# A change to a kernel

A Trainium2 kernel in raw Bass. Each change is traced through the code before it is run; then its result is given, and at the end why.

## The inputs

From the reference program:

~~~python
D_MODEL = 2048
BATCH = 1
SEQ = 256
DEPTH = 1
N_ATTN_HEADS = 8
HEAD_DIM = 128
ATTN_WIDTH = N_ATTN_HEADS * HEAD_DIM
POOL_WIDTH = D_MODEL - ATTN_WIDTH
POOL_WINDOWS = (2, 4, 8, 16)
N_POOL_GROUPS = len(POOL_WINDOWS)
POOL_GROUP_DIM = POOL_WIDTH // N_POOL_GROUPS
MIX_WIDTH = ATTN_WIDTH + POOL_WIDTH
IN_PROJ_WIDTH = 3 * ATTN_WIDTH + POOL_WIDTH
MOBA_BLOCK = 256
MOBA_TOPK = 3
Q_CHUNK = 32
ROT_DIM = HEAD_DIM // 4
ROPE_THETA = 500000.0
D_FF = 5632
EPS = 1e-6
NEG_INF = -1e30
MAX_POS_OFFSET = 1024
kernel_name = "hymba_moba_pool_macaron_layer"
_drawn_inputs = setup_inputs
def setup_inputs(seed: int = 0) -> dict:
    key = jax.random.key(seed)
    ks = jax.random.split(key, 20)
    f32 = jnp.float32
    def normal(k, shape, fan_in):
        return jax.random.normal(k, shape, f32) * (fan_in ** -0.5)
    def gain(k, shape):
        return 1.0 + 0.02 * jax.random.normal(k, shape, f32)
    x = jax.random.normal(ks[0], (BATCH, SEQ, D_MODEL), f32)
    offsets = jax.random.randint(ks[1], (BATCH, 1), 0, MAX_POS_OFFSET, dtype=jnp.int32)
    positions = (jnp.arange(SEQ, dtype=jnp.int32)[None, :] + offsets).astype(jnp.int32)
    return {
        "x": x,
        "positions": positions,
        "norm_ffn1": gain(ks[2], (DEPTH, D_MODEL)),
        "w1_gate": normal(ks[3], (DEPTH, D_MODEL, D_FF), D_MODEL),
        "w1_up": normal(ks[4], (DEPTH, D_MODEL, D_FF), D_MODEL),
        "w1_down": normal(ks[5], (DEPTH, D_FF, D_MODEL), D_FF),
        "norm_mix": gain(ks[6], (DEPTH, D_MODEL)),
        "w_in": normal(ks[7], (DEPTH, D_MODEL, IN_PROJ_WIDTH), D_MODEL),
        "pool_w": normal(ks[8], (DEPTH, N_POOL_GROUPS, POOL_GROUP_DIM, POOL_GROUP_DIM), POOL_GROUP_DIM),
        "pool_scale": 1.0 + 0.1 * jax.random.normal(ks[9], (DEPTH, POOL_WIDTH), f32),
        "w_out": normal(ks[10], (DEPTH, MIX_WIDTH, D_MODEL), MIX_WIDTH),
        "norm_ffn2": gain(ks[11], (DEPTH, D_MODEL)),
        "w2_gate": normal(ks[12], (DEPTH, D_MODEL, D_FF), D_MODEL),
        "w2_up": normal(ks[13], (DEPTH, D_MODEL, D_FF), D_MODEL),
        "w2_down": normal(ks[14], (DEPTH, D_FF, D_MODEL), D_FF),
        "norm_final": gain(ks[15], (D_MODEL,)),
    }
def setup_inputs(seed=0):
    import zlib
    import numpy as np
    out = dict(_drawn_inputs(seed))
    spreads = {}
    factors = {'norm_ffn1': 6.471, 'norm_mix': 5.027, 'norm_ffn2': 8.0, 'norm_final': 2.747}
    for name, (base, spread) in spreads.items():
        noise = np.random.default_rng([zlib.crc32(name.encode()), seed]).standard_normal(out[name].shape)
        drawn = base * np.exp(spread * noise) if base else spread * noise
        out[name] = __import__('jax').numpy.asarray(drawn.astype(out[name].dtype))
    for name, factor in factors.items():
        out[name] = (out[name] * factor).astype(out[name].dtype)
    return out
~~~

## The kernel

This version passes the check below. Parts that the changes do not touch are left out, as marked.

~~~python
from contextlib import ExitStack
import numpy as np
import concourse.bass as bass
from concourse import mybir
F32 = mybir.dt.float32
F32R = mybir.dt.float32r
I32 = mybir.dt.int32
ALU = mybir.AluOpType
ACT = mybir.ActivationFunctionType
AX_X = mybir.AxisListType.X
P = 128
D = 2048
S = 256
FF = 5632
HEADS = 8
HD = 128
AW = HEADS * HD
WINDOWS = (2, 4, 8, 16)
GROUPS = len(WINDOWS)
ROT = HD // 4
THETA = 500000.0
EPS = 1e-6
MASKED = -1e30
SCALE = HD ** -0.5
KT = D // P
FT = FF // P
SB = 4
QCOLS = SB * P
GATE_SBS = FF // QCOLS
PIECE_K = 2
SB_PIECES = KT // PIECE_K
DOWN_PAIRS = KT // 2
DOWN_COLS = 2 * P
DOWN_CHUNKS = [(11 * a + b, n) for a in range(4) for b, n in ((0, 6), (6, 5))]
DOWN_PIECES = [(11 * a + b, n) for a in range(4) for b, n in ((0, 3), (3, 3), (6, 3), (9, 2))]
PAIR_PIECES = len(DOWN_PIECES)
RAW_SLOTS = 4
SPLIT_SLOTS = 4
TURN = 2 * RAW_SLOTS
PIECE = PIECE_K * QCOLS
FFN_TURNS = (2 * GATE_SBS * SB_PIECES + DOWN_PAIRS * PAIR_PIECES) // TURN
GATE_TURNS = 2 * GATE_SBS * SB_PIECES // TURN
MID_TURNS = 12
Q0, K0, Q1, K1, V0, V1, U0, U1, W0 = range(0, 72, 8)
MID_PIECES = MID_TURNS * TURN
HEAD_STEP = 3
SCORES_AT, TURN_AT, VALUES_AT = 36, 39, 43
POOL_HI_AT, POOL_LO_AT = 67, 68
W0_ORDER = (0, 1, 3, 2)
TWO_PI = 2 * np.pi
PI_A = 6.28125
PI_B = float(np.float32(np.round((TWO_PI - PI_A) * 2.0 ** 20) / 2.0 ** 20))
PI_C = float(np.float32(TWO_PI - PI_A - PI_B))
ROUND_MAGIC = 1.5 * 2.0 ** 23
PI_32 = float(np.nextafter(np.float32(np.pi), np.float32(0)))
def layer_kernel(nc, x, positions, norm_ffn1, w1_gate, w1_up, w1_down, norm_mix, w_in, pool_w,
                 pool_scale, w_out, norm_ffn2, w2_gate, w2_up, w2_down, norm_final,
                 c_ident, c_mask, c_ratio, c_freq, out):
    with ExitStack() as ctx:
        place = [(nc.sbuf_base + 31) // 32 * 32]
        def at(name, shape, dt, offset=None):
            size = 4
            for n in shape[1:]:
                size *= n
            if offset is None:
                offset = place[0]
                place[0] += (size + 31) // 32 * 32
            return nc.alloc_sbuf_tensor_at(name, shape, dt, offset=offset)
        xT = at("xT", [P, KT, S], F32)
# ... lines 70 to 72 left out
        h_at = place[0]
        h = at("h", [P, FT, 2 * S], F32R)
        h32 = at("h32", [P, FT, 2 * S], F32, h_at)
        raw = at("raw", [P, RAW_SLOTS, 2 * PIECE], F32)
# ... lines 77 to 82 left out
        ident = at("ident", [P, P], F32)
        gains = at("gains", [P, 4 * KT + 8], F32)
# ... lines 85 to 87 left out
        rows = at("rows", [P, 2, D], F32, h_at)
# ... lines 89 to 107 left out
        negmax = at("negmax", [P, 2, 2], F32)
        rowsum = at("rowsum", [P, 2, 2], F32)
        rowinv = at("rowinv", [P, 2, 2], F32)
        freq = at("freq", [ROT, 2], F32)
        assert place[0] <= h_at + FT * 2 * S * 4, place[0] - h_at
        place[0] = end
        gain_rows = at("gain_rows", [4 * KT + 8, P], F32, h_at + 16384)
        banks = ctx.enter_context(nc.psum_tensor("banks", [P, 8, 512], F32))
        def sem(name):
            return ctx.enter_context(nc.semaphore(name))
        const_landed = sem("const_landed")
        x_landed = [sem(f"x_landed{j}") for j in range(4)]
        mixconst_landed = sem("mixconst_landed")
        raw_landed = [sem(f"raw_landed{j}") for j in range(RAW_SLOTS)]
        hi_ready = sem("hi_ready")
        lo_ready = sem("lo_ready")
        piece_used = sem("piece_used")
        ones_ready = sem("ones_ready")
        gains_turned = sem("gains_turned")
        gains_ready = sem("gains_ready")
        x_turned = sem("x_turned")
        quad_read = sem("quad_read")
        x_updated = sem("x_updated")
        act_hi_ready = sem("act_hi_ready")
        act_ready = sem("act_ready")
        half_copied = sem("half_copied")
        gate_scaled = sem("gate_scaled")
        silu_ready = sem("silu_ready")
# ... lines 136 to 172 left out
        attn_ready = sem("attn_ready")
        final_turned = sem("final_turned")
        row_scaled_act = sem("row_scaled_act")
        row_scaled_dve = sem("row_scaled_dve")
        out_stored = sem("out_stored")
        ffns = [
            dict(gate=w1_gate, up=w1_up, down=w1_down, turn=0, sb=0, upd=4, act=0),
            dict(gate=w2_gate, up=w2_up, down=w2_down, turn=FFN_TURNS + MID_TURNS,
                 sb=2 * GATE_SBS + DOWN_PAIRS + 10, upd=4 + DOWN_PAIRS + 4, act=2 * KT),
        ]
        MID_TURN = FFN_TURNS
        MID_SB = 2 * GATE_SBS + DOWN_PAIRS
        MID_UPD = 4 + DOWN_PAIRS
        END_TURN = 2 * FFN_TURNS + MID_TURNS
        FINAL_UPD = 4 + 2 * DOWN_PAIRS + 4
        gain_of = lambda norm, k: gains[:, norm * KT + k:norm * KT + k + 1]
        block = ctx.enter_context(nc.Block())
        @block.sync
        def _(sp):
            def load(dst, src, turn, c, wait=True):
                if wait:
                    sp.wait_ge(lo_ready, turn * TURN + 2 * c - 2 * RAW_SLOTS + 2)
                sp.dma_start(dst, src).then_inc(raw_landed[c % RAW_SLOTS], 16)
            def load_wide(w, kc, col, turn, c, wait=True):
                load(raw[:, c % RAW_SLOTS, :].rearrange("p (t n) -> p t n", n=QCOLS),
                     w[kc * 4 * P:(kc + 1) * 4 * P, bass.ds(col, QCOLS)]
                     .rearrange("(t p) n -> p t n", p=P), turn, c, wait)
            def load_gate_up(f, i, first):
                turn = f["turn"] + 2 * i
                for c in range(8):
                    load_wide(f["gate"] if c < 4 else f["up"], c % 4, i * QCOLS, turn, c,
                              not (first and c < RAW_SLOTS))
            def load_down_two(f, i):
                turn = f["turn"] + GATE_TURNS + 4 * i
                for c in range(16):
                    k, n = DOWN_CHUNKS[c % 8]
                    load(raw[:, c % RAW_SLOTS, 0:n * DOWN_COLS]
                         .rearrange("p (t n) -> p t n", n=DOWN_COLS),
                         f["down"][k * P:(k + n) * P,
                                   bass.ds(i * 2 * DOWN_COLS + (c // 8) * DOWN_COLS, DOWN_COLS)]
                         .rearrange("(t p) n -> p t n", p=P), turn, c)
            for f in ffns:
                load_gate_up(f, 0, f["turn"] == 0)
                with sp.Fori(1, GATE_SBS) as i:
                    load_gate_up(f, i, False)
                with sp.Fori(0, DOWN_PAIRS // 2) as i:
                    load_down_two(f, i)
                if f["turn"] == 0:
                    for c in range(4 * MID_TURNS):
                        sb, kc = c // 4, c % 4
                        if c < 32:
                            col = (0, AW, QCOLS, AW + QCOLS, 2 * AW, 2 * AW + QCOLS,
                                   3 * AW + QCOLS, 3 * AW)[sb]
                            load_wide(w_in, kc, col, MID_TURN, c)
                        else:
                            load_wide(w_out, W0_ORDER[kc], (sb - 8) * QCOLS, MID_TURN, c)
            for j in range(4):
                sp.wait_ge(row_scaled_act, j + 1)
                sp.wait_ge(row_scaled_dve, j + 1)
                sp.dma_start(out[:, j * 512:(j + 1) * 512].rearrange("(t p) n -> p t n", p=P),
                             rows[:, :, j * 512:(j + 1) * 512]).then_inc(out_stored, 16)
            sp.wait_ge(out_stored, 4 * 16)
        @block.tensor
        def _(pe):
            def multiply(turn, p, bank, tiles, k_first, width, operand, last_tile):
                s = p % SPLIT_SLOTS
                pe.wait_ge(lo_ready, turn * TURN + p + 1)
                for b in range(width // P):
                    for j, k in enumerate(tiles):
# ... lines 242 to 245 left out
                        mm = pe.matmul(banks[:, bank + b, 0:S], w_lo[:, s, w],
                                       operand[:, k, 0:S], start=False, stop=last,
                                       skip_group_check=True)
                mm.then_inc(piece_used, 1)
            def multiply_sb(turn, p, quad, operand=None, act_from=None):
                n = p % SB_PIECES
                if act_from is not None:
                    pe.wait_ge(act_ready, act_from + PIECE_K * (n + 1))
                multiply(turn, p, 4 * quad, (PIECE_K * n, PIECE_K * n + 1), 0, QCOLS,
                         act if operand is None else operand, KT - 1)
            def sum_squares(norm, cols):
                pe.wait_ge(squares_taken, 8 * (norm + 1))
                pe.wait_ge(ones_ready, 1)
                b = 4
                if norm < 3:
                    for half in range(2):
                        mm = pe.matmul(banks[:, b, 0:S], ones[:, :],
                                       square_sum[:, half * S:(half + 1) * S],
                                       start=half == 0, stop=half == 1)
                if cols:
                    for t in range(2):
                        for half in range(2):
                            mm = pe.matmul(banks[:, b, S + t:S + t + 1],
                                           square_sum[:, half * S + t * P:half * S + (t + 1) * P],
                                           ones[:, 0:1], start=half == 0, stop=half == 1)
                mm.then_inc(sumsq_ready, 1)
            def gate_up(f, i, first):
                turn, m = f["turn"] + 2 * i, f["sb"] + 2 * i
                if f["turn"] or not first:
                    pe.wait_ge(quad_read, m - 1)
                for p in range(8):
                    multiply_sb(turn, p, 0, act_from=f["act"] if first else None)
                if first:
                    if f["turn"]:
                        pe.wait_ge(quad_read, m)
                    sum_squares(0 if f["turn"] == 0 else 2, False)
                    pe.wait_ge(meansq_ready, 1 if f["turn"] == 0 else 3)
                else:
                    pe.wait_ge(quad_read, m)
                for p in range(8, 16):
                    multiply_sb(turn, p, 1)
            def down_two(f, i):
                turn, m = f["turn"] + GATE_TURNS + 4 * i, f["sb"] + 2 * GATE_SBS + 2 * i
                hs = 0 if f["turn"] == 0 else GATE_SBS
                for p in range(2 * PAIR_PIECES):
                    quad = p // PAIR_PIECES
                    if p % PAIR_PIECES == 0:
                        pe.wait_ge(quad_read, m + quad - 1)
                    k, n = DOWN_PIECES[p % PAIR_PIECES]
                    if quad == 0:
                        pe.wait_ge(h_ready, hs + (k + n - 1) // SB + 1)
                    multiply(turn, p, 4 * quad, range(k, k + n), 0, DOWN_COLS, h, FT - 1)
            def multiply_rows(p, vb):
                n, s = p % SB_PIECES, p % SPLIT_SLOTS
                pe.wait_ge(lo_ready, MID_TURN * TURN + p + 1)
                for t in range(2):
                    bank = banks[:, 2 - 2 * vb + t, :]
                    hi, lo = slice(t * P, (t + 1) * P), slice(S + t * P, S + (t + 1) * P)
                    for j in range(PIECE_K):
# ... lines 305 to 308 left out
                        mm = pe.matmul(bank, act[:, k, hi], w_lo[:, s, w], start=False,
                                       stop=k == KT - 1)
                mm.then_inc(piece_used, 1)
            def head_scores(hd):
                if hd == 0:
                    pe.wait_ge(quad_read, MID_SB + 4)
                pe.wait_ge(qk_ready, 2 if hd < 4 else 4)
                if hd >= 2:
                    pe.wait_ge(scores_masked, hd - 1)
                for t in range(2):
                    mm = pe.matmul(banks[:, 4 + hd % 2, t * S:(t + 1) * S],
                                   qk[:, hd, t * P:(t + 1) * P], qk[:, HEADS + hd, :],
                                   start=True, stop=True)
                mm.then_inc(scores_ready, 1)
            def head_turn(hd):
                pe.wait_ge(probs_ready, hd + 1)
                if hd >= 1:
                    pe.wait_ge(probsT_ready, hd)
                for j, (q, k) in enumerate(((0, 0), (1, 0), (1, 1))):
                    mm = pe.transpose(banks[:, 6, j * P:(j + 1) * P],
                                      probs[:, hd % 2, q * S + k * P:q * S + (k + 1) * P],
                                      ident[:, :])
                mm.then_inc(probs_turned, 1)
            def head_values(hd):
                pe.wait_ge(probsT_ready, hd + 1)
                pe.wait_ge(v_ready, 2 if hd < 4 else 4)
                if hd >= 1:
                    pe.wait_ge(attn_ready, hd)
                d = slice(hd * HD, (hd + 1) * HD)
                pe.matmul(banks[:, 7, 0:S], v[:, 0, d], probsT[:, hd % 2, 0:S],
                          start=True, stop=False, skip_group_check=True)
                pe.matmul(banks[:, 7, P:S], v[:, 1, d], probsT[:, hd % 2, S:S + P],
                          start=False, stop=True, skip_group_check=True).then_inc(values_ready, 1)
            def mix_groups(gs, done, n):
                pe.wait_ge(done, n)
                pe.wait_ge(attn_ready, HEADS)
                if gs[0] == 0:
                    pe.wait_ge(pool_mix_ready, 4)
                for g in gs:
                    for db in range(2):
                        for c in range(2):
                            mm = pe.matmul(banks[:, 4 + 2 * (g % 2) + db, 0:S],
                                           pool_w_sb[:, g, c, db * P:(db + 1) * P],
                                           u[:, 2 * g + c, :], start=c == 0, stop=c == 1)
                        mm.then_inc(pool_mixed, 1)
            def middle():
                for p in range(MID_PIECES):
# ... lines 356 to 374 left out
                    else:
                        sb, n = (p - W0) // 8, p % 8
                        if n == 0:
                            pe.wait_ge(quad_read, MID_SB + 6 if sb == 0 else MID_SB + 5 + sb)
                        k = 4 * W0_ORDER[n // 2] + PIECE_K * (n % 2)
                        if sb == 0:
# ... lines 381 to 389 left out
                    if (p - VALUES_AT) % HEAD_STEP == 0 and 0 <= (p - VALUES_AT) // HEAD_STEP < HEADS:
                        head_values((p - VALUES_AT) // HEAD_STEP)
                    if p == POOL_HI_AT:
                        mix_groups((2, 3), pooled_hi_groups, 2)
                    if p == POOL_LO_AT:
                        mix_groups((0, 1), pooled_lo_groups, 2)
            pe.wait_ge(const_landed, 16 * 6)
            pe.transpose(banks[:, 7, 0:4 * KT + 8], gain_rows[:, :],
                         ident[0:4 * KT + 8, 0:4 * KT + 8]).then_inc(gains_turned, 1)
            pe.wait_ge(gains_ready, 1)
            for j in range(4):
                pe.wait_ge(x_landed[j], 16)
                for k in range(4 * j, 4 * j + 4):
                    for t in range(2):
                        mm = pe.transpose(banks[:, k // 2, (k % 2) * S + t * P:(k % 2) * S + (t + 1) * P],
                                          rows[:, t, k * P:(k + 1) * P], ident[:, :])
                mm.then_inc(x_turned, 1)
            pe.wait_ge(x_updated, 4)
            for f in ffns:
                gate_up(f, 0, True)
                with pe.Fori(1, GATE_SBS) as i:
                    gate_up(f, i, False)
                with pe.Fori(0, DOWN_PAIRS // 2) as i:
                    down_two(f, i)
                if f["turn"] == 0:
                    middle()
            pe.wait_ge(quad_read, ffns[1]["sb"] + 2 * GATE_SBS + DOWN_PAIRS)
            sum_squares(3, True)
            for j in range(4):
                pe.wait_ge(act_hi_ready, 3 * KT + 4 * j + 4)
                if j == 0:
                    pe.wait_ge(meansq_ready, 4)
                for t in range(2):
                    for k in range(4):
                        mm = pe.transpose(banks[:, 4 * t + j, k * P:(k + 1) * P],
                                          act32[:, 4 * j + k, t * P:(t + 1) * P], ident[:, :])
                mm.then_inc(final_turned, 1)
        @block.scalar
        def _(act_e):
            def round_piece(turn, p, n, width, fresh=False):
                s = p % SPLIT_SLOTS
                if p % 2 == 0:
                    act_e.wait_ge(raw_landed[(p // 2) % RAW_SLOTS], (turn + p // TURN + 1) * 16)
                if not (fresh and p < SPLIT_SLOTS):
                    act_e.wait_ge(piece_used, turn * TURN + p - SPLIT_SLOTS + 1)
                off, n = piece_span(p, n, width)
                act_e.activation(w_hi[:, s, 0:n], raw[:, (p // 2) % RAW_SLOTS, off:off + n],
                                 ACT.Copy).then_inc(hi_ready, 1)
            def copy_half(quad, tiles, dst, count):
                act_e.wait_ge(piece_used, count)
                act_e.activation(dst, banks[:, 4 * quad:4 * quad + tiles, S:2 * S],
                                 ACT.Copy).then_inc(half_copied, 1)
            def feed(norm, k, n, upd):
                act_e.wait_ge(x_updated, upd)
                for j in range(n):
                    if norm < 3:
                        act_e.activation(act[:, bass.ds(k + j, 1), 0:S], xT[:, bass.ds(k + j, 1), :],
                                         ACT.Copy, scale=gains[:, bass.ds(k + norm * KT + j, 1)])\
                             .then_inc(act_hi_ready, 1)
                    else:
                        act_e.activation(act32[:, bass.ds(k + j, 1), 0:S], xT[:, bass.ds(k + j, 1), :],
                                         ACT.Copy, scale=gains[:, bass.ds(k + norm * KT + j, 1)])\
                             .then_inc(act_hi_ready, 1)
            def square(k, done=None):
                if done is not None:
                    act_e.wait_ge(squares_taken, done)
                act_e.activation(squares[:, :].rearrange("p (a q) -> p a q", a=2),
                                 xT[:, bass.ds(k, 2), :], ACT.Square).then_inc(squares_ready, 1)
            def square_roots(norm):
                act_e.wait_ge(meansq_ready, norm + 1)
                if norm in COL_NORMS:
                    ins = act_e.activation(col_tmp[:, 0, :], r_col[:, :], ACT.Sqrt)
                if norm in ROW_NORMS:
                    ins = act_e.activation(squares[:, 0:S], r_row[:, :], ACT.Sqrt)
                ins.then_inc(roots_ready, 1)
            def gate_up(f, i, first):
                turn, m = f["turn"] + 2 * i, f["sb"] + 2 * i
                fi = (0 if f["turn"] == 0 else GATE_SBS) + i
                fresh = first and f["turn"] == 0
                for p in range(16):
                    if p == 14:
                        act_e.wait_ge(gate_scaled, fi + 1)
                    round_piece(turn, p, PIECE_K, QCOLS, fresh)
                    if fresh and p < 8 and p % 2 == 1:
                        j = p // 2
                        feed(0, 4 * j, 4, j + 1)
                        square(4 * j, 2 * j if j else None)
                        square(4 * j + 2, 2 * j + 1)
                    if first and f["turn"] and p in (3, 5):
                        w_update(3, p)
                    if not first and p == 3:
                        copy_half(1, SB, h32[:, bass.ds(SB * i - SB, SB), S:2 * S], turn * TURN)
                    if not first and p == 5:
                        round_h(SB * i - SB, fi)
                    if p == 11:
                        copy_half(0, SB, h32[:, bass.ds(SB * i, SB), 0:S], (turn + 1) * TURN)
                    if first and p == 11:
                        square_roots(0 if fresh else 2)
                    if p == 14:
                        silu(SB * i)
            def silu(k):
                act_e.activation(h32[:, bass.ds(k, SB), 0:S], h32[:, bass.ds(k, SB), 0:S],
                                 ACT.Silu).then_inc(silu_ready, 1)
            def round_h(k, n):
                act_e.wait_ge(product_ready, n)
                act_e.activation(h[:, bass.ds(k, SB), 0:S], h32[:, bass.ds(k, SB), S:2 * S],
                                 ACT.Copy).then_inc(h_hi_ready, 1)
            def pair_update(f, k, pair, count, step):
                norm = 1 if f["turn"] == 0 else 3
                if step == 0:
# ... lines 500 to 524 left out
            def w_update(sb, p):
                k = SB * sb
                if p == 3:
                    act_e.wait_ge(piece_used, MID_TURN * TURN + W0 + 8 * (sb + 1))
                    act_e.activation(act32[:, k:k + SB, S:2 * S],
                                     banks[:, 4 * (sb % 2):4 * (sb % 2) + SB, S:2 * S],
                                     ACT.Copy).then_inc(half_copied, 1)
                else:
                    feed(2, k, SB, MID_UPD + sb + 1)
                    square(k, 16 + 2 * sb)
                    square(k + 2, 16 + 2 * sb + 1)
            def middle():
                for p in range(MID_PIECES):
# ... lines 538 to 583 left out
                    if (p - TURN_AT - 4) % HEAD_STEP == 0 and 0 <= hd < HEADS:
# ... lines 585 to 587 left out
                        act_e.activation(probsT[:, hd % 2, :], banks[:, 6, 0:3 * P],
                                         ACT.Copy).then_inc(probsT_ready, 1)
                    hd = (p - VALUES_AT - 4) // HEAD_STEP
                    if (p - VALUES_AT - 4) % HEAD_STEP == 0 and 0 <= hd < HEADS:
                        act_e.wait_ge(values_ready, hd + 1)
                        act_e.activation(h[:, hd, 0:S], banks[:, 7, 0:S],
                                         ACT.Copy).then_inc(attn_hi_ready, 1)
                    if p in (POOL_HI_AT + 4, POOL_LO_AT + 4):
                        gs = (2, 3) if p == POOL_HI_AT + 4 else (0, 1)
# ... lines 597 to 599 left out
                                act_e.activation(h[:, HEADS + 2 * g + db, 0:S],
                                                 banks[:, 4 + 2 * (g % 2) + db, 0:S], ACT.Copy,
                                                 scale=gains[:, 4 * KT + 2 * g + db:4 * KT + 2 * g + db + 1])\
                                     .then_inc(pool_mix_hi, 1)
                    if p >= W0 + 8 and p % 8 in (3, 5):
                        w_update((p - W0) // 8 - 1, p % 8)
            act_e.dma_start(ident[:, :], c_ident).then_inc(const_landed, 16)
            for n, g in enumerate((norm_ffn1, norm_mix, norm_ffn2)):
                act_e.dma_start(gain_rows[n * KT:(n + 1) * KT, :],
                                g.rearrange("l (k p) -> (l k) p", p=P)).then_inc(const_landed, 16)
            act_e.dma_start(gain_rows[3 * KT:4 * KT, :],
                            norm_final.rearrange("(k p) -> k p", p=P)).then_inc(const_landed, 16)
            act_e.dma_start(gain_rows[4 * KT:4 * KT + 8, :],
                            pool_scale.rearrange("l (k p) -> (l k) p", p=P)).then_inc(const_landed, 16)
            for j in range(4):
                act_e.dma_start(rows[:, :, j * 512:(j + 1) * 512],
                                x[:, j * 512:(j + 1) * 512].rearrange("(t p) n -> p t n", p=P))\
                     .then_inc(x_landed[j], 16)
            act_e.wait_ge(gains_ready, 1)
            for f in ffns:
                gate_up(f, 0, True)
                with act_e.Fori(1, GATE_SBS) as i:
                    gate_up(f, i, False)
                down_two(f, 0, True)
                with act_e.Fori(1, DOWN_PAIRS // 2) as i:
# ... lines 625 to 632 left out
            for j in range(4):
                act_e.wait_ge(final_turned, j + 1)
                act_e.activation(rows[:, 0, j * 512:(j + 1) * 512], banks[:, j, :], ACT.Copy,
                                 scale=r_col[:, 0:1]).then_inc(row_scaled_act, 1)
        @block.vector
        def _(dve):
            def split_piece(turn, p, n, width):
                s = p % SPLIT_SLOTS
                dve.wait_ge(hi_ready, turn * TURN + p + 1)
                off, n = piece_span(p, n, width)
                dve.tensor_tensor(w_lo[:, s, 0:n], raw[:, (p // 2) % RAW_SLOTS, off:off + n],
                                  w_hi[:, s, 0:n].bitcast(F32), ALU.subtract)\
                   .then_inc(lo_ready, 1)
            def feed(norm, k, n, count):
                for j in range(n):
                    dve.wait_ge(act_hi_ready, count + j + 1)
                    dve.scalar_tensor_tensor(
                        act[:, bass.ds(k + j, 1), S:2 * S], xT[:, bass.ds(k + j, 1), :],
                        gains[:, bass.ds(k + norm * KT + j, 1)],
                        act[:, bass.ds(k + j, 1), 0:S].bitcast(F32),
                        ALU.mult, ALU.subtract).then_inc(act_ready, 1)
            def mean_square(norm):
                dve.wait_ge(sumsq_ready, norm + 1)
                if norm in COL_NORMS:
                    ins = dve.tensor_scalar(r_col[:, :], banks[:, 4, S:S + 2], 1.0 / D, EPS,
                                            ALU.mult, ALU.add)
                if norm in ROW_NORMS:
                    ins = dve.tensor_scalar(r_row[:, :], banks[:, 4, 0:S], 1.0 / D, EPS,
                                            ALU.mult, ALU.add)
                ins.then_inc(meansq_ready, 1)
            newton_steps = [0]
            def inverse_root(norm):
                def step(ins):
                    newton_steps[0] += 1
                    ins.then_inc(newton_step, 1)
                    dve.wait_ge(newton_step, newton_steps[0])
# ... lines 669 to 681 left out
            def across(row, n):
                return row.unsqueeze(1).to_broadcast([row.shape[0], n, S])
            def add_half(quad, dst, m, half):
                dve.wait_ge(half_copied, half)
                dve.tensor_tensor(dst, banks[:, 4 * quad:4 * quad + SB, 0:S], dst,
                                  ALU.add).then_inc(quad_read, 1)
                dve.wait_ge(quad_read, m)
            def gate_up(f, i, first):
                turn, m = f["turn"] + 2 * i, f["sb"] + 2 * i
                fi = (0 if f["turn"] == 0 else GATE_SBS) + i
                fresh = first and f["turn"] == 0
                norm = 0 if f["turn"] == 0 else 2
                for p in range(16):
                    split_piece(turn, p, PIECE_K, QCOLS)
                    if fresh and p in (1, 3, 5, 7):
                        feed(0, 4 * (p // 2), 4, 4 * (p // 2))
                    if first and f["turn"] and p in (3, 6):
                        w_update(3, p)
                    if not first and p == 3:
                        product(i, f, m)
                    if not first and p == 6:
                        split_h(SB * i - SB, fi)
                    if first and p == 10:
                        mean_square(norm)
                    if p == 11:
                        add_half(0, h32[:, bass.ds(SB * i, SB), 0:S], m + 1, m + 1)
                    if p == 12:
                        if first:
                            inverse_root(norm)
                        g = h32[:, bass.ds(SB * i, SB), 0:S]
                        dve.tensor_tensor(g, g, across(r_row[:, :], SB),
                                          ALU.mult).then_inc(gate_scaled, 1)
            def product(i, f, m):
                fi = (0 if f["turn"] == 0 else GATE_SBS) + i
                k = SB * i - SB
                up = h32[:, bass.ds(k, SB), S:2 * S]
                add_half(1, up, m, m)
                dve.tensor_tensor(up, up, across(r_row[:, :], SB), ALU.mult).then_inc(up_scaled, 1)
                dve.wait_ge(up_scaled, fi)
                dve.wait_ge(silu_ready, fi)
                dve.tensor_tensor(up, up, h32[:, bass.ds(k, SB), 0:S],
                                  ALU.mult).then_inc(product_ready, 1)
            def split_h(k, n):
                dve.wait_ge(h_hi_ready, n)
                dve.tensor_tensor(h[:, bass.ds(k, SB), S:2 * S], h32[:, bass.ds(k, SB), S:2 * S],
                                  h[:, bass.ds(k, SB), 0:S].bitcast(F32),
                                  ALU.subtract).then_inc(h_ready, 1)
            def update(quad, tiles, k, weight, m):
                dve.wait_ge(half_copied, m)
                xs = xT[:, bass.ds(k, tiles), :]
                dve.scalar_tensor_tensor(xs, banks[:, 4 * quad:4 * quad + tiles, 0:S], weight, xs,
                                         ALU.mult, ALU.add).then_inc(quad_read, 1)
                dve.wait_ge(quad_read, m)
                dve.tensor_tensor(xs, xs, act32[:, bass.ds(k, tiles), S:2 * S],
                                  ALU.add).then_inc(x_updated, 1)
            def pair_update(f, k, pair, quad, step):
                if step == 0:
                    update(quad, 2, k, 0.5, f["sb"] + 2 * GATE_SBS + pair + 1)
                elif f["turn"] == 0:
                    feed(1, k, 2, KT + k)
            def down_two(f, i, first):
                turn = f["turn"] + GATE_TURNS + 4 * i
                for p in range(2 * PAIR_PIECES):
                    split_piece(turn, p, DOWN_PIECES[p % PAIR_PIECES][1], DOWN_COLS)
                    if first and p == 3:
                        product(GATE_SBS, f, f["sb"] + 2 * GATE_SBS)
                    if first and p == 6:
                        split_h(FT - SB, (1 if f["turn"] == 0 else 2) * GATE_SBS)
                    if not first and p in (3, 6):
                        pair_update(f, 4 * i - 2, 2 * i - 1, 1, p == 6)
                    if p in (19, 22):
                        pair_update(f, 4 * i, 2 * i, 0, p == 22)
            def w_update(sb, p):
                if p == 3:
                    update(sb % 2, SB, SB * sb, 1.0, MID_SB + 6 + sb + 1)
                else:
                    feed(2, SB * sb, SB, 2 * KT + SB * sb)
# ... lines 759 to 761 left out
                def step(ins):
                    n[0] += 1
                    ins.then_inc(trig_step, 1)
                    dve.wait_ge(trig_step, n[0])
# ... lines 766 to 807 left out
                def step(ins):
                    n[0] += 1
                    ins.then_inc(window_step, 1)
                    dve.wait_ge(window_step, n[0])
# ... lines 812 to 826 left out
            def middle():
                for p in range(MID_PIECES):
# ... lines 829 to 878 left out
                    if (p - VALUES_AT - 5) % HEAD_STEP == 0 and 0 <= hd < HEADS:
                        dve.wait_ge(attn_hi_ready, hd + 1)
                        dve.tensor_tensor(h[:, hd, S:2 * S], banks[:, 7, 0:S],
                                          h[:, hd, 0:S].bitcast(F32),
                                          ALU.subtract).then_inc(attn_ready, 1)
                    if p in (POOL_HI_AT + 4, POOL_LO_AT + 4):
                        gs = (2, 3) if p == POOL_HI_AT + 4 else (0, 1)
                        for j, g in enumerate(gs):
                            for db in range(2):
                                k = HEADS + 2 * g + db
                                dve.wait_ge(pool_mix_hi, (4 if gs[0] == 0 else 0) + 2 * j + db + 1)
                                dve.scalar_tensor_tensor(
                                    h[:, k, S:2 * S], banks[:, 4 + 2 * (g % 2) + db, 0:S],
                                    gains[:, 4 * KT + 2 * g + db:4 * KT + 2 * g + db + 1],
                                    h[:, k, 0:S].bitcast(F32), ALU.mult,
                                    ALU.subtract).then_inc(pool_mix_ready, 1)
                    if p >= W0 + 8 and p % 8 in (3, 6):
                        w_update((p - W0) // 8 - 1, p % 8)
            dve.memset(ones[:, :], 1.0).then_inc(ones_ready, 1)
            dve.wait_ge(gains_turned, 1)
            dve.tensor_copy(gains[:, :], banks[:, 7, 0:4 * KT + 8]).then_inc(gains_ready, 1)
            for j in range(4):
                dve.wait_ge(x_turned, j + 1)
                dve.tensor_copy(xT[:, 4 * j:4 * j + 4, :].rearrange("p (b k) q -> p b (k q)", b=2),
                                banks[:, 2 * j:2 * j + 2, :]).then_inc(x_updated, 1)
            for f in ffns:
                gate_up(f, 0, True)
                with dve.Fori(1, GATE_SBS) as i:
                    gate_up(f, i, False)
                down_two(f, 0, True)
                with dve.Fori(1, DOWN_PAIRS // 2) as i:
# ... lines 910 to 915 left out
            for j in range(4):
                dve.wait_ge(final_turned, j + 1)
                dve.tensor_scalar(rows[:, 1, j * 512:(j + 1) * 512], banks[:, 4 + j, :],
                                  r_col[:, 1:2], None, ALU.mult).then_inc(row_scaled_dve, 1)
        @block.gpsimd
        def _(pool):
            def sum_squares(norm):
                for n in range(8):
                    pool.wait_ge(squares_ready, 8 * norm + n + 1)
                    if n == 0:
                        if norm:
                            pool.wait_ge(sumsq_ready, norm)
                        pool.tensor_copy(square_sum[:, :], squares[:, :]).then_inc(squares_taken, 1)
                    else:
                        pool.wait_ge(squares_taken, 8 * norm + n)
                        pool.tensor_tensor(square_sum[:, :], square_sum[:, :], squares[:, :],
                                           ALU.add).then_inc(squares_taken, 1)
            def far_windows():
                n = [0]
                def step(ins):
                    n[0] += 1
                    ins.then_inc(pool_step, 1)
                    pool.wait_ge(pool_step, n[0])
                for g in (3, 2):
                    own = u[:, 2 * g:2 * g + 2, :]
                    cur = own
                    for j in range(g + 1):
                        d = 2 ** j
                        nxt = window[:, j % 2, :, :]
                        pool.tensor_copy(nxt[:, :, 0:d], cur[:, :, 0:d])
                        step(pool.tensor_tensor(nxt[:, :, d:S], cur[:, :, d:S], cur[:, :, 0:S - d],
                                                ALU.add))
                        cur = nxt
                    step(pool.tensor_tensor(cur[:, :, 0:16], cur[:, :, 0:16],
                                            ratio[:, g, :].unsqueeze(1).to_broadcast([P, 2, 16]),
                                            ALU.mult))
                    step(pool.tensor_scalar(cur, cur, 1.0 / WINDOWS[g], None, ALU.mult))
                    pool.tensor_tensor(own, cur, own, ALU.subtract).then_inc(pooled_hi_groups, 1)
            for norm in range(4):
                sum_squares(norm)
                if norm == 1:
                    pool.wait_ge(qk_ready, 4)
                    pool.wait_ge(u_ready, 1)
                    far_windows()
TRIG_STEPS = 10
ROW_NORMS = (0, 1, 2)
COL_NORMS = (1, 3)
QK_TILES = (0, HEADS, SB, HEADS + SB)
def piece_span(p, n, width):
    first = (n if n * width == PIECE or n == 3 else 3) * width
    return (first if p % 2 else 0), n * width
_INS = ["x", "positions", "norm_ffn1", "w1_gate", "w1_up", "w1_down", "norm_mix", "w_in", "pool_w",
        "pool_scale", "w_out", "norm_ffn2", "w2_gate", "w2_up", "w2_down", "norm_final"]
_DROP_LEAD = {"x", "w1_gate", "w1_up", "w1_down", "w_in", "pool_w", "w_out", "w2_gate", "w2_up",
# ... lines 970 to 985 left out
def build(nc, args):
    layer_kernel(nc, **args)
def kernel(**inputs):
# ... lines 989 to 995 left out
    for name, a in named.items():
        arrays[f"in_{name}"] = a
        ap = nc.dram_tensor(f"in_{name}", a.shape, _mybir.dt.from_np(a.dtype),
                            kind="ExternalInput").ap()
        args[name] = ap[0] if name in _DROP_LEAD else ap
    o = nc.dram_tensor("out_0", (1, S, D), _mybir.dt.float32, kind="ExternalOutput").ap()
# ... lines 1002 to 1006 left out
~~~

## The check

Each version is built for the chip and then run in the instruction-level simulator with its race detector on. The run must end, and the outputs must be finite and agree with the reference within bounds. A version can fail by a data race, a semaphore race, a deadlock, NaN or inf, wrong values, a read of memory that it has not written, or a refusal by the build. The simulator fills memory that was never written with NaN and refuses most reads of bytes that still belong to an earlier tile. The race detector takes semaphore waits and drains, with what follows from them, as order. Queue order serves between TensorE's matmuls and transposes, except in the row-tile case below; on another engine it does not order a compute instruction's write after an earlier compute instruction's read, whatever the distance. It also counts as data races, when nothing orders them, two engines on one PSUM bank and 32-partition quadrant, reads included; two matmuls from different row tiles of one tiling mode into one bank and quadrant; and two Pool instructions in which different Q7 cores both read or both write the same 16 partitions, the cores being counted from each operand's start partition. A wait on an engine's compute instruction covers its earlier compute instructions. Most reads of SBUF or PSUM bytes last written under another tensor's name are refused, padding included.

## Change 1, to the kernel above

~~~diff
--- before.py
+++ after.py
@@ -111,11 +111,14 @@
         freq = at("freq", [ROT, 2], F32)
         assert place[0] <= h_at + FT * 2 * S * 4, place[0] - h_at
         place[0] = end
-        gain_rows = at("gain_rows", [4 * KT + 8, P], F32, h_at + 16384)
+        gain_rows = at("gain_rows", [3 * KT + 8, P], F32, h_at + 16384)
+        first_gain_rows = at("first_gain_rows", [KT, P], F32, h_at + 16384 + 4 * P)
         banks = ctx.enter_context(nc.psum_tensor("banks", [P, 8, 512], F32))
         def sem(name):
             return ctx.enter_context(nc.semaphore(name))
+        first_const_landed = sem("first_const_landed")
         const_landed = sem("const_landed")
+        first_half_landed = sem("first_half_landed")
         x_landed = [sem(f"x_landed{j}") for j in range(4)]
         mixconst_landed = sem("mixconst_landed")
         raw_landed = [sem(f"raw_landed{j}") for j in range(RAW_SLOTS)]
@@ -126,6 +129,7 @@
         gains_turned = sem("gains_turned")
         gains_ready = sem("gains_ready")
         x_turned = sem("x_turned")
+        x_copied = sem("x_copied")
         quad_read = sem("quad_read")
         x_updated = sem("x_updated")
         act_hi_ready = sem("act_hi_ready")
@@ -176,16 +180,14 @@
         row_scaled_dve = sem("row_scaled_dve")
         out_stored = sem("out_stored")
         ffns = [
-            dict(gate=w1_gate, up=w1_up, down=w1_down, turn=0, sb=0, upd=4, act=0),
+            dict(gate=w1_gate, up=w1_up, down=w1_down, turn=0, sb=0, upd=0, act=0),
             dict(gate=w2_gate, up=w2_up, down=w2_down, turn=FFN_TURNS + MID_TURNS,
-                 sb=2 * GATE_SBS + DOWN_PAIRS + 10, upd=4 + DOWN_PAIRS + 4, act=2 * KT),
+                 sb=2 * GATE_SBS + DOWN_PAIRS + 10, upd=DOWN_PAIRS + 4, act=2 * KT),
         ]
         MID_TURN = FFN_TURNS
         MID_SB = 2 * GATE_SBS + DOWN_PAIRS
-        MID_UPD = 4 + DOWN_PAIRS
+        MID_UPD = DOWN_PAIRS
         END_TURN = 2 * FFN_TURNS + MID_TURNS
-        FINAL_UPD = 4 + 2 * DOWN_PAIRS + 4
-        gain_of = lambda norm, k: gains[:, norm * KT + k:norm * KT + k + 1]
         block = ctx.enter_context(nc.Block())
         @block.sync
         def _(sp):
@@ -211,8 +213,32 @@
                          f["down"][k * P:(k + n) * P,
                                    bass.ds(i * 2 * DOWN_COLS + (c // 8) * DOWN_COLS, DOWN_COLS)]
                          .rearrange("(t p) n -> p t n", p=P), turn, c)
+            def load_start():
+                def x_chunk(j):
+                    sp.dma_start(rows[:, :, j * 512:(j + 1) * 512],
+                                 x[:, j * 512:(j + 1) * 512].rearrange("(t p) n -> p t n", p=P))\
+                      .then_inc(x_landed[j], 16)
+                def first_half(half, done):
+                    sp.dma_start(raw[:, 0, half * PIECE:(half + 1) * PIECE]
+                                 .rearrange("p (t n) -> p t n", n=QCOLS),
+                                 w1_gate[2 * half * P:2 * (half + 1) * P, 0:QCOLS]
+                                 .rearrange("(t p) n -> p t n", p=P)).then_inc(done, 16)
+                x_chunk(0)
+                first_half(0, first_half_landed)
+                x_chunk(1)
+                first_half(1, raw_landed[0])
+                x_chunk(2)
+                load_wide(w1_gate, 1, 0, 0, 1, False)
+                x_chunk(3)
+                load_wide(w1_gate, 2, 0, 0, 2, False)
+                load_wide(w1_gate, 3, 0, 0, 3, False)
+                for c in range(4, 8):
+                    load_wide(w1_up, c % 4, 0, 0, c)
             for f in ffns:
-                load_gate_up(f, 0, f["turn"] == 0)
+                if f["turn"] == 0:
+                    load_start()
+                else:
+                    load_gate_up(f, 0, False)
                 with sp.Fori(1, GATE_SBS) as i:
                     load_gate_up(f, i, False)
                 with sp.Fori(0, DOWN_PAIRS // 2) as i:
@@ -269,16 +295,34 @@
                                            square_sum[:, half * S + t * P:half * S + (t + 1) * P],
                                            ones[:, 0:1], start=half == 0, stop=half == 1)
                 mm.then_inc(sumsq_ready, 1)
+            def turn_x(j):
+                pe.wait_ge(x_landed[j], 16)
+                for pair in (2 * j, 2 * j + 1):
+                    if pair >= 4:
+                        pe.wait_ge(x_copied, pair - 3)
+                    for i in range(2):
+                        for t in range(2):
+                            mm = pe.transpose(banks[:, 4 + pair % 4, i * S + t * P:i * S + (t + 1) * P],
+                                              rows[:, t, (2 * pair + i) * P:(2 * pair + i + 1) * P],
+                                              ident[:, :])
+                    mm.then_inc(x_turned, 1)
             def gate_up(f, i, first):
                 turn, m = f["turn"] + 2 * i, f["sb"] + 2 * i
                 if f["turn"] or not first:
                     pe.wait_ge(quad_read, m - 1)
                 for p in range(8):
+                    if first and f["turn"] == 0 and p in (2, 4):
+                        turn_x(p // 2 + 1)
                     multiply_sb(turn, p, 0, act_from=f["act"] if first else None)
                 if first:
                     if f["turn"]:
                         pe.wait_ge(quad_read, m)
                     sum_squares(0 if f["turn"] == 0 else 2, False)
+                    if f["turn"] == 0:
+                        pe.wait_ge(const_landed, 16 * 4)
+                        pe.transpose(banks[:, 5, 0:3 * KT + 8], gain_rows[:, :],
+                                     ident[0:3 * KT + 8, 0:3 * KT + 8]).then_inc(gains_turned, 1)
+                        pe.wait_ge(gains_ready, 2)
                     pe.wait_ge(meansq_ready, 1 if f["turn"] == 0 else 3)
                 else:
                     pe.wait_ge(quad_read, m)
@@ -393,18 +437,12 @@
                         mix_groups((2, 3), pooled_hi_groups, 2)
                     if p == POOL_LO_AT:
                         mix_groups((0, 1), pooled_lo_groups, 2)
-            pe.wait_ge(const_landed, 16 * 6)
-            pe.transpose(banks[:, 7, 0:4 * KT + 8], gain_rows[:, :],
-                         ident[0:4 * KT + 8, 0:4 * KT + 8]).then_inc(gains_turned, 1)
+            pe.wait_ge(first_const_landed, 16 * 2)
+            pe.transpose(banks[:, 7, 0:KT], first_gain_rows[:, :],
+                         ident[0:KT, 0:KT]).then_inc(gains_turned, 1)
+            turn_x(0)
             pe.wait_ge(gains_ready, 1)
-            for j in range(4):
-                pe.wait_ge(x_landed[j], 16)
-                for k in range(4 * j, 4 * j + 4):
-                    for t in range(2):
-                        mm = pe.transpose(banks[:, k // 2, (k % 2) * S + t * P:(k % 2) * S + (t + 1) * P],
-                                          rows[:, t, k * P:(k + 1) * P], ident[:, :])
-                mm.then_inc(x_turned, 1)
-            pe.wait_ge(x_updated, 4)
+            turn_x(1)
             for f in ffns:
                 gate_up(f, 0, True)
                 with pe.Fori(1, GATE_SBS) as i:
@@ -428,7 +466,9 @@
         def _(act_e):
             def round_piece(turn, p, n, width, fresh=False):
                 s = p % SPLIT_SLOTS
-                if p % 2 == 0:
+                if fresh and p == 0:
+                    act_e.wait_ge(first_half_landed, 16)
+                elif p % 2 == 0 or (fresh and p == 1):
                     act_e.wait_ge(raw_landed[(p // 2) % RAW_SLOTS], (turn + p // TURN + 1) * 16)
                 if not (fresh and p < SPLIT_SLOTS):
                     act_e.wait_ge(piece_used, turn * TURN + p - SPLIT_SLOTS + 1)
@@ -470,9 +510,16 @@
                     if p == 14:
                         act_e.wait_ge(gate_scaled, fi + 1)
                     round_piece(turn, p, PIECE_K, QCOLS, fresh)
-                    if fresh and p < 8 and p % 2 == 1:
-                        j = p // 2
-                        feed(0, 4 * j, 4, j + 1)
+                    if fresh and p < 8:
+                        if p == 0:
+                            act_e.wait_ge(gains_ready, 1)
+                        act_e.wait_ge(x_copied, p + 1)
+                        for k in (2 * p, 2 * p + 1):
+                            act_e.activation(act[:, k, 0:S], xT[:, k, :], ACT.Copy,
+                                             scale=gains[:, k:k + 1]).then_inc(act_hi_ready, 1)
+                    if fresh and p in (3, 5, 7, 9):
+                        j = (p - 3) // 2
+                        act_e.wait_ge(x_copied, 2 * j + 2)
                         square(4 * j, 2 * j if j else None)
                         square(4 * j + 2, 2 * j + 1)
                     if first and f["turn"] and p in (3, 5):
@@ -603,19 +650,16 @@
                                      .then_inc(pool_mix_hi, 1)
                     if p >= W0 + 8 and p % 8 in (3, 5):
                         w_update((p - W0) // 8 - 1, p % 8)
-            act_e.dma_start(ident[:, :], c_ident).then_inc(const_landed, 16)
-            for n, g in enumerate((norm_ffn1, norm_mix, norm_ffn2)):
+            act_e.dma_start(ident[:, :], c_ident).then_inc(first_const_landed, 16)
+            act_e.dma_start(first_gain_rows[:, :], norm_ffn1.rearrange("l (k p) -> (l k) p", p=P))\
+                 .then_inc(first_const_landed, 16)
+            for n, g in enumerate((norm_mix, norm_ffn2)):
                 act_e.dma_start(gain_rows[n * KT:(n + 1) * KT, :],
                                 g.rearrange("l (k p) -> (l k) p", p=P)).then_inc(const_landed, 16)
-            act_e.dma_start(gain_rows[3 * KT:4 * KT, :],
+            act_e.dma_start(gain_rows[2 * KT:3 * KT, :],
                             norm_final.rearrange("(k p) -> k p", p=P)).then_inc(const_landed, 16)
-            act_e.dma_start(gain_rows[4 * KT:4 * KT + 8, :],
+            act_e.dma_start(gain_rows[3 * KT:3 * KT + 8, :],
                             pool_scale.rearrange("l (k p) -> (l k) p", p=P)).then_inc(const_landed, 16)
-            for j in range(4):
-                act_e.dma_start(rows[:, :, j * 512:(j + 1) * 512],
-                                x[:, j * 512:(j + 1) * 512].rearrange("(t p) n -> p t n", p=P))\
-                     .then_inc(x_landed[j], 16)
-            act_e.wait_ge(gains_ready, 1)
             for f in ffns:
                 gate_up(f, 0, True)
                 with act_e.Fori(1, GATE_SBS) as i:
@@ -692,9 +736,17 @@
                 fresh = first and f["turn"] == 0
                 norm = 0 if f["turn"] == 0 else 2
                 for p in range(16):
+                    if fresh and p < 8:
+                        dve.wait_ge(x_turned, p + 1)
+                        dve.tensor_copy(xT[:, 2 * p:2 * p + 2, :].rearrange("p k q -> p (k q)"),
+                                        banks[:, 4 + p % 4, :]).then_inc(x_copied, 1)
                     split_piece(turn, p, PIECE_K, QCOLS)
-                    if fresh and p in (1, 3, 5, 7):
-                        feed(0, 4 * (p // 2), 4, 4 * (p // 2))
+                    if fresh and p < 8:
+                        feed(0, 2 * p, 2, 2 * p)
+                    if fresh and p == 9:
+                        dve.wait_ge(gains_turned, 2)
+                        dve.tensor_copy(gains[:, KT:4 * KT + 8],
+                                        banks[:, 5, 0:3 * KT + 8]).then_inc(gains_ready, 1)
                     if first and f["turn"] and p in (3, 6):
                         w_update(3, p)
                     if not first and p == 3:
@@ -896,11 +948,7 @@
                         w_update((p - W0) // 8 - 1, p % 8)
             dve.memset(ones[:, :], 1.0).then_inc(ones_ready, 1)
             dve.wait_ge(gains_turned, 1)
-            dve.tensor_copy(gains[:, :], banks[:, 7, 0:4 * KT + 8]).then_inc(gains_ready, 1)
-            for j in range(4):
-                dve.wait_ge(x_turned, j + 1)
-                dve.tensor_copy(xT[:, 4 * j:4 * j + 4, :].rearrange("p (b k) q -> p b (k q)", b=2),
-                                banks[:, 2 * j:2 * j + 2, :]).then_inc(x_updated, 1)
+            dve.tensor_copy(gains[:, 0:KT], banks[:, 7, 0:KT]).then_inc(gains_ready, 1)
             for f in ffns:
                 gate_up(f, 0, True)
                 with dve.Fori(1, GATE_SBS) as i:
~~~

### Trace

1. The hunks, in order.
- Allocation: `gain_rows` shrinks to [56, 128]; new `first_gain_rows` [16, 128] at `h_at + 16384 + 512`; new semaphores `first_const_landed`, `first_half_landed`, `x_copied`.
- Constants: `upd` and `MID_UPD` drop by 4; `FINAL_UPD` and `gain_of` are deleted.
- SP: `load_start` issues the four x chunks and splits the first weight chunk in halves.
- PE: `turn_x(j)` transposes x pairs into banks 4..7; chunks 2 and 3 move into `gate_up`; a second gain transpose goes into bank 5.
- PE start: first gain transpose into bank 7, `turn_x(0)`, `gains_ready` wait, `turn_x(1)`; the wait `x_updated >= 4` goes.
- ACT: new `round_piece` waits; the norm-0 feed waits on `x_copied`; squares move to p = 3, 5, 7, 9.
- ACT start: constant DMAs on two semaphores; x DMAs removed.
- DVE: one bank-to-`xT` copy per p < 8, feed per pair, second gain copy at p = 9; the start copies 16 gain columns.

2. Deleted names. Is `FINAL_UPD` or `gain_of` still used? No printed line uses either. `down_two`, `pair_update`, `middle` and the engine tails are partly left out, and the diff shows no hunk there. The shift by 4 matches the four `x_updated` increments removed from the DVE start: the first FFN gives `DOWN_PAIRS` = 8 increments, so `feed(2, k, SB, MID_UPD + sb + 1)` waits for 9 at sb = 0, the first `w_update` increment.

3. Placement inside `h`. `rows` takes 2·2048·4 = 16384 bytes per partition. `gain_rows` takes bytes 16384..16896 and `first_gain_rows` 16896..17408, both offsets multiples of 32 and disjoint. One `h` tile is 2048 bytes, so both lie in tile 8, and `rows` in tiles 0..7. Does `h32` overwrite them early? `copy_half(0, ...)` at p = 11, i = 0 writes tiles 0..3 after `piece_used >= 8`; that increment sits on a matmul issued after `turn_x(3)` (p = 4), so it covers every read of `rows`. Tile 8 is first written at i = 2, p = 11, after `piece_used >= 40`, well past both gain transposes. Each new name is written by its own DMA before the transpose reads it.

4. DMA counts. `first_const_landed` gets two DMAs and PE waits for 32, the full count. `const_landed` gets norm_mix, norm_ffn2, norm_final, pool_scale, four DMAs, and the wait is 64. Rows 0..16, 16..32, 32..48, 48..56 land in `gains` columns 16..72, the old layout. `raw_landed[0]` still gets one increment in turn 0, from half 1: `w1_gate` rows 256..512 into `raw[:, 0, 1024:2048]`. ACT at p = 0 waits `first_half_landed >= 16` and reads offset 0; at p = 1 it waits `raw_landed[0] >= 16` and reads offset 1024. The reload of slot 0 (c = 4) waits `lo_ready >= 2`, which follows both reads on ACT and DVE.

5. Bank 7. The gain transpose writes bank 7, DVE reads it and increments `gains_ready`. `turn_x(0)` uses banks 4, 5 only. Pair 3 writes bank 7 in `turn_x(1)`, behind `pe.wait_ge(gains_ready, 1)`. That line orders them.

6. Pairs and banks. Pair n goes to bank 4 + n % 4, columns i·256 + t·128, which matches the (k q) layout of the copy. `x_turned` reaches n + 1 after pair n and DVE at p waits `x_turned >= p + 1`. Pair 4 reuses bank 4 after `x_copied >= 1`, pair 5 after 2, pair 7 reuses bank 7 after 4. The gate matmuls use banks 0..3, which the x path no longer touches, so the removed `x_updated >= 4` wait has nothing left to guard there.

7. Can the start deadlock? PE before piece 2 needs `x_copied` 1 and 2: DVE copies 0 and 1, which need `x_turned` 2 and DVE's p = 0 work, fed by ACT round 0 and its activations. Before piece 4 PE needs `x_copied` 3 and 4; DVE copy 3 follows split 2 and feed 2, and ACT rounds p < 4 without `piece_used`. DVE copy 4 needs `turn_x(2)`, issued after piece 1. ACT round 4 needs `piece_used >= 1`; round 7 needs 4, and piece 3 precedes `turn_x(3)`. DVE copy 6 needs pair 6, which needs only `x_copied >= 3`. No cycle appears.

8. Squares and the p = 8..9 stretch. ACT round 8 needs `piece_used` 5, round 9 needs 6; then at p = 9, j = 3 it squares tiles 12..15 after `x_copied >= 8` and `squares_taken` 6, 7. Pool reaches 8, PE finishes piece 7 and passes `sum_squares`. The second gain transpose follows, DVE at p = 9 (split 9 needs only `hi_ready` 10) copies it, `gains_ready` = 2; p = 10 needs round 10 (`piece_used` 7) and gives `meansq_ready` = 1. PE then runs pieces 8..15.

9. Late writes to banks 4 and 5. `sum_squares` writes bank 4, last read by copy 4; the gain transpose writes bank 5, last read by copy 5. PE waited `act_ready >= 16` at piece 7, incremented by DVE feed 7, issued after copies 4..7, and a wait on an engine's compute instruction covers its earlier compute instructions. Pieces 8..15 write banks 4..7 after `gains_ready >= 2` and `meansq_ready >= 1`. PE on bank 5 while DVE could read bank 4 is a different bank.

10. Reads of `xT` and `gains`. ACT at p reads pair p after `x_copied >= p + 1`, and gains 0..15 after `gains_ready >= 1`. DVE `feed` reads `xT` written by DVE itself. The Trainium skill, VectorE: DVE Perf Modes, says a same-engine read after write can be stale without a semaphore. Here `dve.wait_ge(act_hi_ready, count + j + 1)` with count 2p waits on an ACT activation that itself waited on `x_copied >= p + 1` and `gains_ready >= 1`, so the order follows. The copy into `gains[:, 16:72]` at p = 9 overlaps no column read at that time. Its first printed readers, norm 1 feeds, wait on `x_updated`, a later DVE increment; the DVE feed follows through `act_hi_ready`. The dropped `act_e.wait_ge(gains_ready, 1)` reappears at p = 0.

11. Operands. Transposes of fp32 [16,128] and [56,128] with matching `ident` corners write 16 and 56 columns of one bank; the DVE copies have one PSUM input of 512 fp32 and an SBUF output. Both gain transposes start at partition 0, as do all other PE operands shown, so no second row position enters; they differ in tile size only. Bank 7 is ordered by step 5. Bank 5 is reordered through DVE waits on both sides. Totals of `act_hi_ready` (16), `act_ready` (16) and `squares_ready` (8) for norm 0 are unchanged.

12. Weighing. No printed wait is unmet and no new access lacks an order. The remaining risk lies in left-out lines that might use a deleted name or an unshifted `x_updated` count. The riskiest new access is the second gain transpose into bank 5, closed by `pe.wait_ge(act_ready, act_from + PIECE_K * (n + 1))` before it and `pe.wait_ge(gains_ready, 2)` after it. The version should pass.

Verdict before the run: it passes the check (chance of passing: 77 in 100).

### Result

The version passed the check. It also gave the right result on a Trainium2 chip.

## Why change 1 passed

A near version failed with a data race:

~~~text
PsumBankConflict: PSUM bank conflict (core 0): DVE READ(banks) and the earlier Activation READ(banks) both use PSUM bank 4, partitions 0-31, and nothing orders them: the earlier instruction is Activation instruction #9 and engine DVE is only synchronized with Activation instructions through #8.
Prior Instruction I-4651 : ACT Activation out=[dt.float32r@act_50_set+512:[[8192, 128], [1, 256]]] in=[dt.float32@banks_set+2304:[[4096, 128], [1, 256]], 0, dt.float32@gains_62_set+1:[[72, 128], [1, 1]], 0] func=ActivationFunctionType.Copy  update:S[act_hi_ready]++1
[cut]
~~~

From that version to this one (the hunks that bear on the fault; 2 others are left out):

~~~diff
--- before.py
+++ after.py
@@ -180,15 +181,12 @@
         out_stored = sem("out_stored")
         ffns = [
-            dict(gate=w1_gate, up=w1_up, down=w1_down, turn=0, sb=0, upd=4, act=0),
+            dict(gate=w1_gate, up=w1_up, down=w1_down, turn=0, sb=0, upd=0, act=0),
             dict(gate=w2_gate, up=w2_up, down=w2_down, turn=FFN_TURNS + MID_TURNS,
-                 sb=2 * GATE_SBS + DOWN_PAIRS + 10, upd=4 + DOWN_PAIRS + 4, act=2 * KT),
+                 sb=2 * GATE_SBS + DOWN_PAIRS + 10, upd=DOWN_PAIRS + 4, act=2 * KT),
         ]
         MID_TURN = FFN_TURNS
         MID_SB = 2 * GATE_SBS + DOWN_PAIRS
-        MID_UPD = 4 + DOWN_PAIRS
+        MID_UPD = DOWN_PAIRS
         END_TURN = 2 * FFN_TURNS + MID_TURNS
-        FINAL_UPD = 4 + 2 * DOWN_PAIRS + 4
-        x_bank = lambda j: 4 + 2 * (j % 2)
-        turned_x = lambda k: banks[:, x_bank(k // 4) + k % 4 // 2, k % 2 * S:(k % 2 + 1) * S]
         block = ctx.enter_context(nc.Block())
         @block.sync
@@ -515,11 +514,11 @@
                         if p == 0:
                             act_e.wait_ge(gains_ready, 1)
-                        act_e.wait_ge(x_turned, p // 2 + 1)
+                        act_e.wait_ge(x_copied, p + 1)
                         for k in (2 * p, 2 * p + 1):
-                            act_e.activation(act[:, k, 0:S], turned_x(k), ACT.Copy,
+                            act_e.activation(act[:, k, 0:S], xT[:, k, :], ACT.Copy,
                                              scale=gains[:, k:k + 1]).then_inc(act_hi_ready, 1)
                     if fresh and p in (3, 5, 7, 9):
                         j = (p - 3) // 2
-                        act_e.wait_ge(x_updated, j + 1)
+                        act_e.wait_ge(x_copied, 2 * j + 2)
                         square(4 * j, 2 * j if j else None)
                         square(4 * j + 2, 2 * j + 1)
@@ -738,17 +737,11 @@
                 norm = 0 if f["turn"] == 0 else 2
                 for p in range(16):
+                    if fresh and p < 8:
+                        dve.wait_ge(x_turned, p + 1)
+                        dve.tensor_copy(xT[:, 2 * p:2 * p + 2, :].rearrange("p k q -> p (k q)"),
+                                        banks[:, 4 + p % 4, :]).then_inc(x_copied, 1)
                     split_piece(turn, p, PIECE_K, QCOLS)
                     if fresh and p < 8:
-                        for k in (2 * p, 2 * p + 1):
-                            dve.wait_ge(act_hi_ready, k + 1)
-                            dve.scalar_tensor_tensor(
-                                act[:, k, S:2 * S], turned_x(k), gains[:, k:k + 1],
-                                act[:, k, 0:S].bitcast(F32), ALU.mult,
-                                ALU.subtract).then_inc(act_ready, 1)
-                    if fresh and p in (1, 3, 5, 7):
-                        j = p // 2
-                        dve.tensor_copy(
-                            xT[:, 4 * j:4 * j + 4, :].rearrange("p (b k) q -> p b (k q)", b=2),
-                            banks[:, x_bank(j):x_bank(j) + 2, :]).then_inc(x_updated, 1)
+                        feed(0, 2 * p, 2, 2 * p)
                     if fresh and p == 9:
                         dve.wait_ge(gains_turned, 2)
~~~

The exposed place is the start, where transposed x sits in PSUM banks 4..7 and both ScalarE and VectorE need it. The deciding rule is in the Trainium skill, PSUM — Partial Sum Buffer: two engines on one bank and quadrant collide, even read against read on disjoint columns. The message enforces the same rule.

In the near version both engines read `turned_x(k)`, and tiles 0 and 1 share bank 4. The printed Activation reads `banks_set+2304` (4·512 + 256), uses `gains_62_set+1` and writes `act_50_set+512`: tile k = 1. The DVE instruction is cut from the message. It is likely the `scalar_tensor_tensor` for k = 0, whose `dve.wait_ge(act_hi_ready, k + 1)` waits for 1. That covers #8, likely the k = 0 activation, but not #9, which may still be reading the other half of bank 4.

In this version the x pairs have one PSUM reader, the `dve.tensor_copy` from `banks[:, 4 + p % 4, :]`. ScalarE reads `xT[:, k, :]` in SBUF behind `act_e.wait_ge(x_copied, p + 1)`. `feed(0, 2 * p, 2, 2 * p)` keeps the same per-tile `act_hi_ready` wait, which is enough because its operands are in SBUF. This version was also right on the chip; the near version on a chip: not run.

The trace in hindsight. Steps 6 and 10 decided it: the DVE copy takes each pair out of PSUM, and ScalarE reads `xT` after `x_copied >= p + 1`. Neither step names the ScalarE and VectorE bank conflict that this avoids; step 12 ranked bank 5 riskiest.

Step 7 is false in "needs only `x_copied >= 3`": pair 6 also waits for `x_landed[3]` to reach 16 and is issued behind piece 3, which needs `act_ready >= 8`. No cycle results. Step 11's "one PSUM input of 512 fp32" holds for the eight x copies only: the two gain copies read 16 and 56 columns. Nothing turns on it.

Step 2 rested on left-out lines, as did step 10, whose ScalarE norm 1 feed call is not printed. The pass settles both doubts of step 12: no deleted name is evaluated and no `x_updated` count fails.

To carry over. When a change hands transposed tiles in PSUM to both ScalarE and VectorE, list the readers per bank and quadrant rather than per column range. A per-tile wait does not cover the other engine's read of the next tile in the same bank.
